# A change to a kernel

A Trainium2 kernel in raw Bass. Each change is traced through the code before it is run; then its result is given, and at the end why.

## The inputs

From the reference program:

~~~python
D_MODEL = 1024
BATCH = 1
SEQ = 512
DEPTH = 1
GRID_W = 64
CTX_LEN = 256
N_FOURIER_GROUPS = 4
FOURIER_GROUP_W = 128
FOURIER_W = N_FOURIER_GROUPS * FOURIER_GROUP_W
N_HEADS = 8
QK_NOPE = 64
QK_ROPE = 32
HEAD_QK = QK_NOPE + QK_ROPE
V_DIM = 64
Q_LORA = 256
KV_LORA = 128
MLA_W = N_HEADS * V_DIM
N_BRANCH = 2
D_FF = 4 * D_MODEL
D_IN = FOURIER_W + Q_LORA + KV_LORA + QK_ROPE + N_BRANCH * D_MODEL
ROPE_THETA = 10000.0
Q_BLOCK = 128
EPS = 1e-6
D_MIX = D_MODEL
D_CONV = D_MIX // 2
D_MLSTM = D_MIX - D_CONV
N_HEADS_2 = 4
HEAD_DIM = D_MLSTM // N_HEADS_2
CONV_WIDTH = 31
QK_CONV_WIDTH = 4
CHUNK = 128
N_GROUPS = 4
EXPERTS_PER_GROUP = 8
N_EXPERTS = N_GROUPS * EXPERTS_PER_GROUP
TOP_K = 2
D_EXPERT = D_MODEL // 2
MOE_BLOCK = 256
F_BIAS_LO = 3.0
F_BIAS_HI = 6.0
D_IN_2 = 2 * D_CONV + 4 * D_MLSTM + 2 * N_HEADS_2
_drawn_inputs = setup_inputs
def setup_inputs(seed=0):
    out = dict(first_inputs(seed))
    for name, value in second_inputs(seed + 1).items():
        if name != "x":
            out[name + "_2"] = value
    return out
def setup_inputs(seed=0):
    import zlib
    import numpy as np
    out = dict(_drawn_inputs(seed))
    spreads = {}
    factors = {'ctx': 3.928,
     'norm1_g': 4.459,
     'b_gate': 8.0,
     'q_norm_g': 8.0,
     'kv_norm_g': 8.0,
     'q_gain': 8.0,
     'k_gain': 8.0,
     'conv_b_2': 3.221,
     'conv_ln_g_2': 4.904,
     'conv_ln_b_2': 4.77,
     'qk_conv_b_2': 5.825,
     'mlstm_norm_g_2': 3.062,
     'norm_ffn_g_2': 2.908,
     'router_group_b_2': 8.0,
     'router_expert_b_2': 5.622,
     'final_norm_g_2': 2.806}
    for name, (base, spread) in spreads.items():
        noise = np.random.default_rng([zlib.crc32(name.encode()), seed]).standard_normal(out[name].shape)
        drawn = base * np.exp(spread * noise) if base else spread * noise
        out[name] = __import__('jax').numpy.asarray(drawn.astype(out[name].dtype))
    for name, factor in factors.items():
        out[name] = (out[name] * factor).astype(out[name].dtype)
    return out
~~~

## The kernel

This version passes the check below. Parts that the changes do not touch are left out, as marked.

~~~python
from contextlib import ExitStack
import concourse.bass as bass
from concourse import mybir
import numpy as np
F32 = mybir.dt.float32
FR = mybir.dt.float32r
BF = mybir.dt.bfloat16
I32 = mybir.dt.int32
U32 = mybir.dt.uint32
ALU = mybir.AluOpType
ACT = mybir.ActivationFunctionType
AX = mybir.AxisListType
P = 128
# ... lines 14 to 23 left out
def rope_tables():
    rows = T // 64
    row = np.repeat(np.arange(rows, dtype=np.float32), 64)
    col = np.tile(np.arange(64, dtype=np.float32), rows)
    freqs = (np.float32(10000.0) ** (-np.arange(8, dtype=np.float32) / np.float32(8))).astype(np.float32)
    ar = row[:, None] * freqs[None, :]
    ac = col[:, None] * freqs[None, :]
    ang = np.concatenate([ar, ar, ac, ac], axis=-1)
    return np.cos(ang).astype(np.float32), np.sin(ang).astype(np.float32)
def layout_constants():
    cols = {}
    n = 0
    for name, w in (("ident", 128), ("tri", 128), ("mask", 128), ("sel", 512), ("iota", 32),
                    ("rev", 32), ("dftc", 256), ("j7", 8), ("center", 128), ("pick", 2)):
# ... lines 38 to 40 left out
def constants():
# ... lines 42 to 47 left out
    put("ident", np.eye(P))
# ... lines 49 to 60 left out
    put("dftc", np.concatenate([np.cos(ch), np.sin(ch)], axis=1))
# ... lines 62 to 74 left out
VECTORS = (("ada_b", 48), ("norm1_g", 8), ("norm2_g", 8), ("b_gate", 16), ("q_norm_g", 2), ("kv_norm_g", 1), ("c", 8),
           ("c_ctx", 8), ("norm_mix_g_2", 8), ("norm_ffn_g_2", 8), ("conv_b_2", 4), ("conv_ln_g_2", 4),
           ("conv_ln_b_2", 4), ("b_in_2", 24), ("qk_conv_b_2", 8), ("mlstm_norm_g_2", 4), ("qk_conv_w_2", 32),
           ("conv_w_2", 124), ("q_gain", 1), ("k_gain", 1), ("b_i", 1), ("b_f", 1))
def vector_columns():
    at, n = {}, 0
    for name, w in VECTORS:
        at[name] = n
        n += w
    return at, n
def unit_table():
    units, at = [], {}
# ... lines 87 to 109 left out
    for ch in range(4):
        wide(("up", ch), "w_up", 0, 8, 1024 * ch, 1024 * ch + 1024)
# ... lines 112 to 123 left out
class Book:
# ... lines 125 to 130 left out
    def up(self, name, by, key):
# ... lines 132 to 142 left out
    def done(self, *key):
        if key == (None,):
            return None, 0
        if not self.real:
            return None, 0
        name, n = self.value[key]
        return self.sem(name), n
class Engine:
# ... lines 151 to 154 left out
    def inc(self, *key, on=None):
        return self.book.up(f"{self.name}_{on}" if on else self.s, 1, (self.name,) + key if key else None)
# ... lines 157 to 161 left out
    def land(self, sem, *key):
        return self.book.up("dma_" + sem, 16, ("dma",) + (key or (sem,)))
    def wait_ge(self, sem, value):
        if sem is not None and value > 0 and self.seen.get(id(sem), 0) < value:
            self.e.wait_ge(sem, value)
            self.seen[id(sem)] = value
class Bank:
    def __init__(self, i, t, before):
        self.i, self.t, self.before = i, t, before
class Banks:
# ... lines 172 to 175 left out
        self.at = {}
        self.freed, self.held, self.turn = [(None,)] * len(self.tiles), set(), 0
    def take(self, key, freed, hold=False):
        while self.turn in self.held:
            self.turn = (self.turn + 1) % len(self.tiles)
        i = self.turn
        self.turn = (i + 1) % len(self.tiles)
        assert key not in self.at, key
        b = Bank(i, self.tiles[i], self.freed[i])
        self.freed[i] = freed
        if hold:
            self.held.add(i)
        self.at[key] = b
        return b
    def drop(self, b):
        self.held.discard(b.i)
# ... lines 192 to 197 left out
def build(nc, A, out, ctx):
    def sb(name, shape, dt=F32):
        return ctx.enter_context(nc.sbuf_tensor(name, shape, dt))
    book = Book(lambda name: ctx.enter_context(nc.semaphore(name)))
    done = book.done
# ... lines 203 to 206 left out
    def at(name, off, shape, dt=F32):
        made[name] = made.get(name, 0) + 1
        t = nc.alloc_sbuf_tensor_at(f"{name}{made[name]}", [P] + list(shape), dt, offset=base0 + 4 * off, align_bytes=4)
        return t[tuple(slice(None) for _ in range(len(shape) + 1))]
    O_SQS, O_ROW = 50416, 50928
    O_HH, O_CST, O_SCR, O_RST, O_RAW, O_HL, PH = 4112, 12352, 13712, 14736, 15248, 21392, 33680
    ccols, cw = layout_constants()
    cst = at("cst", O_CST, [cw])
    def C(name):
        o, w = ccols[name]
        return cst[:, o:o + w]
    ident = C("ident")
    columns, width = vector_columns()
    vec = sb("vec", [P, width])
    modc = sb("modc", [P, 48, 2])
    sil = sb("sil", [P, 16])
    rowbuf = at("rowbuf", O_ROW, [512])
    A1, A2 = sb("A1", [P, 8, 2]), sb("A2", [P, 8])
    oneD, oneQ = sb("oneD", [P, 4]), sb("oneQ", [P, 4])
    oneK, one1, one5 = sb("oneK", [P, 128]), sb("one1", [P, 128]), sb("one5", [P, 128])
    eps, warm = sb("eps", [P, 1]), sb("warm", [P, 1])
    z32 = sb("z32", [P, 32])
    rcol = sb("rcol", [P, 16])
    wifs = sb("wifs", [P, 8, 40], FR)
    wifH, wifL = wifs[:, :, 0:36], wifs[:, :, 4:40]
    z4, mp, dec, nml = sb("z4", [4, 128]), sb("mp", [4, 8]), sb("dec", [4, 4]), sb("nml", [4, 4])
    acol, wcol, dbc, ecol = (sb(n, [P, 4, 4]) for n in ("acol", "wcol", "dbc", "ecol"))
    rb = sb("rb", [P, 36])
    ovi = sb("ovi", [1, 16], I32)
    idt, gsl = sb("idt", [P, NBLK], U32), sb("gsl", [P, NBLK])
    idh = sb("idh", [P, 4], U32)
# ... lines 238 to 244 stand in the diff
    mod_sum = {j: (sqs, rst)[j % 2] for j in range(4, 12)}
    xT = at("xT", 0, [DK, T])
    hH, hL = at("hH", O_HH, [DK, T], FR), at("hL", O_HH + 4096, [DK, T], FR)
    silp = at("silp", PH + 14240, [8, 32])
    hd_ = nc.dram_tensor("h_scratch", [T, D], F32, kind="Internal").ap()
    od = nc.dram_tensor("sum_scratch", [T, D], F32, kind="Internal").ap()
    ps = Banks([ctx.enter_context(nc.psum_tensor(f"ps{i}", [P, 512], F32)) for i in range(8)])
    def col(name, i=0):
        return vec[:, columns[name] + i:columns[name] + i + 1]
    def cols(name, n):
        return vec[:, columns[name]:columns[name] + n]
    def bcol(i):
        return col("b_in_2", i)
# ... lines 258 to 263 left out
    half_ring = [Place(O_HL + 4096 * i) for i in (2, 0, 1)]
    units = []
    FIRST_RAW = {n: O_HL + 2048 * n for n in range(6)}
# ... lines 267 to 305 left out
    WINOGRAD = {n: ch for ch in range(1, 4) for n in order["up", ch]}
    BEHIND = {n for ch in range(1, 4) for n in order["dn", ch]}
    for i, (name, k0, k1, n0, n1) in enumerate(table):
        if i == order["g"][0]:
            while half_ring[0].off != O_HL + 4096:
                half_ring.append(half_ring.pop(0))
        if i == order["wo"][0]:
            FIRST_RAW[i], FIRST_RAW[i + 1], FIRST_RAW[i + 2] = O_HH, O_HH + 2048, O_RST
            while half_ring[0].off != O_HL:
# ... lines 315 to 318 left out
        if i in WINOGRAD:
            u = units[stream(A["streamed"][i, :, 0:w], k1 - k0, n1 - n0, False)]
            c = order["up", WINOGRAD[i]].index(i)
            if i == order["up", 1][0]:
                block_user.update({(h.off - O_HL) // 1024 + j: ("pe", "use", h.last.n) for h in half_ring for j in range(4)})
            first = (half_ring[0].off - O_HL) // 1024 + 7 * c
            u.split, u.blocks = True, []
            for j in range(7):
                b = (first + j) % 12
                hi = at("bhi", O_HL + 1024 * b, [4, 128], FR)
                u.blocks.append((hi, at("blo", O_HL + 1024 * b + 512, [4, 128], FR), block_user[b]))
# ... lines 330 to 334 left out
        if i in BEHIND:
            b0 = (units[i].half_off - O_HL) // 1024
# ... lines 337 to 341 left out
    U_UP, U_DN = [order["up", ch] for ch in range(4)], [order["dn", ch] for ch in range(4)]
# ... lines 343 to 367 left out
    AFTER = {U_E["g", 0][0]: (("pe", "den", 3), ("pe", "sum", 11, 3)), U_E["g", 1][1]: (("pe", "gN", 7),)}
# ... lines 369 to 386 left out
    QL = [at("QL", o, [512], FR) for o in (PH + 15360, O_HL + 11264)] * 4
    ropet = at("ropet", PH + 5632, [4, 64])
    kt, qt = at("kt", O_HL, [6, 768]), at("qt", O_HL + 4608, [4, 768])
    KH = [at("KH", O_HL + 8192 + 768 * i, [768], FR) for i in range(2)] * 4
    KL = [at("KL", O_HL + 9728 + 768 * i, [768], FR) for i in range(2)] * 4
    KH[0], KL[0] = at("KH", O_RAW, [768], FR), at("KL", O_RAW + 768, [768], FR)
    krr, Gb = at("krr", O_HL + 7680, [6, 32]), at("Gb", PH + 5888, [2, 32])
    mxs = at("mxs", PH + 16400, [2, 2, 4])
    ssk, ssq = at("ssk", O_HL + 7936, [6, 8]), at("ssq", O_HL + 7984, [4, 8])
    krss = at("krss", O_HL + 8016, [6])
# ... lines 397 to 404 left out
    quad = scr.rearrange("p m t -> p (m t)")
    def block_source(n, j):
        r = units[n].raw
        return (r[:, 0:4, 0:128], S2, S1, S3, r[:, 4:8, 0:128], r[:, 4:8, 128:256], S4)[j]
    def block_low(n, j):
# ... lines 410 to 422 stand in the diff
    aa, bc, Mm, wi, ws = (g5[0:4, i, :] for i in range(5))
    ig, lf, em = aa, Mm, bc
    spare = wifs[:, :, :].rearrange("p k c -> p (k c)")
# ... lines 426 to 432 stand in the diff
    kw = [at("kw", PH + 6264 + 512 * h, [4, 128]) for h in range(4)]
    wr = at("wr", PH + 8192, [8, 36])
    fgb = at("fgb", PH + 11264, [1024])
    grow, gdiag, R1 = at("grow", PH + 12288, [768]), at("gdiag", PH + 13056, [2, 128]), at("R1", PH + 11264, [8, 128], FR)
    xN, hN = at("xN", PH, [4, 1024]), at("hN", PH + 4096, [4, 1024])
# ... lines 438 to 453 left out
    gk, dd = sb("gk", [P, 2, 4]), tmp("dd", 4)
# ... lines 455 to 461 left out
    R1o = at("R1o", O_HL + 8192, [8, 128], FR)
# ... lines 463 to 475 left out
    Y, Ysq = at("Y", O_HL, [4, 1024]), at("Ysq", O_HL + 4096, [4, 1024])
    SC = float(96) ** -0.5
    so = {n: ctx.enter_context(nc.semaphore("o_" + n)) for n in ("ld", "xg", "pe", "act", "dve", "st", "sl", "tab", "step", "one", "made")}
# ... lines 479 to 485 left out
    def hs(h):
        return slice(256 * h, 256 * h + 256)
# ... lines 488 to 509 left out
    def pe_program(p):
        e = p.e
        ps.restart()
        def fill(b, n):
            p.wait_ge(*done("pool", "one"))
            p.wait_ge(*done(*b.before))
            for _ in range(n):
                e.matmul(b.t[:, 0:128], one1[:, :], one1[:, :], start=True, stop=True)
# ... lines 518 to 527 left out
        def mod_columns(i):
# ... lines 529 to 531 left out
            for c in range(2):
                o = 256 * (i % 2) + 128 * c
                ins = e.matmul(b.t[:, 2 * c:2 * c + 2], rowbuf[:, o:o + 128], C("pick"), start=(c == 0), stop=(c == 1))
            ins.then_inc(*p.inc("modT", "first", i))
        def mod_total(j):
# ... lines 537 to 539 left out
            for i in range(4):
                ins = e.matmul(b.t[:, i * 128:(i + 1) * 128], mod_sum[j][:, i * 128:(i + 1) * 128], one1[:, :], start=(i == 0),
# ... lines 542 to 554 left out
        def spread(s, width, freed, hold=False):
            b = ps.take(("spread", s), freed, hold)
# ... lines 557 to 559 left out
            e.matmul(b.t[:, 0:width], one1[:, :], r[:, 0:width], start=True, stop=True).then_inc(*p.inc("spread", s))
# ... lines 561 to 593 left out
        def spread_half(n, h):
            b = ps.take(("spread", n) + part(h), ("dve", "ns", n, 7) + part(h), hold=True)
            p.wait_ge(*done("dve", "spr", n, *part(h)))
            p.wait_ge(*done(*b.before))
            e.matmul(b.t[:, 0:256], one1[:, :], rst[:, hs(h)], start=True, stop=True).then_inc(*p.inc("spread", n, *part(h)))
# ... lines 599 to 620 left out
        def first_by_halves(first, norm):
# ... lines 622 to 633 left out
            ps.drop(ps["spread", norm, 0])
            ps.drop(ps["spread", norm])
# ... lines 636 to 658 left out
        spread(0, 512, ("dve", "ns", 0, 7), hold=True)
# ... lines 660 to 718 left out
        for g in range(4):
# ... lines 720 to 726 left out
            e.matmul(b.t[0:1, 128:256], fE[:, g, 1, 0:1], C("dftc")[:, 0:128], start=True, stop=True).then_inc(
# ... lines 728 to 772 left out
        def last_gate(m, k0, k1):
            n = U_G[7]
            u, m0 = units[n], 128 * (m - 14)
            if k0 == 0:
                p.wait_ge(*done("dve", "lo", n))
                p.wait_ge(*done(*ps.take(("g", m), ("act", "g", m), hold=True).before))
# ... lines 779 to 791 left out
        for i in range(6):
            ins = e.transpose(b.t[:, 32 * i:32 * i + 32], kr[:, i * 128:(i + 1) * 128], ident[0:32, 0:32])
# ... lines 794 to 816 left out
        def prepare(h):
# ... lines 818 to 820 left out
            for j0, nj in ((0, 4), (4, 2)):
                b = ps.take(("kh", h, j0), ("dve", "kl", h, j0))
                p.wait_ge(*done(*b.before))
                for j in range(nj):
                    ins = e.transpose(b.t[0:96, j * 128:(j + 1) * 128], kt[:, j0 + j, h * 96:(h + 1) * 96], ident)
# ... lines 826 to 828 left out
            for j in range(4):
                ins = e.transpose(b.t[0:96, j * 128:(j + 1) * 128], qt[:, j, h * 96:(h + 1) * 96], ident)
# ... lines 831 to 839 left out
        def maxima(h):
# ... lines 841 to 845 left out
            for i in range(4):
                ins = e.transpose(b.t[0:1, i * 128:(i + 1) * 128], mxs[:, h % 2, 0, i:i + 1], ident)
            ins.then_inc(*p.inc("mT", h))
        def scores(h):
# ... lines 850 to 852 left out
            for j in range(6):
                sl = slice(j * 128, (j + 1) * 128)
                b = ps.take(("st", h, j), ("act", "e", h, j))
                p.wait_ge(*done(*b.before))
                e.matmul(b.t[:, :], KH[h][0:97, sl], QH[h][0:97, :], start=True, stop=False)
                e.matmul(b.t[:, :], KL[h][0:96, sl], QH[h][0:96, :], start=False, stop=False)
                e.matmul(b.t[:, :], KH[h][0:96, sl], QL[h][0:96, :], start=False, stop=True).then_inc(*p.inc("st", h, j))
        def values(h, j0=0, j1=6):
            b = ps["v", h] if j0 else ps.take(("v", h), ("dve", "av", h), hold=True)
# ... lines 862 to 875 left out
        for h in range(8):
# ... lines 877 to 884 left out
            if 0 < h < 7:
                ps.drop(ps["v", h - 1])
# ... lines 887 to 889 left out
        ps.drop(ps["v", 6])
        ps.drop(ps["v", 7])
# ... lines 892 to 950 left out
        for ch in range(4):
            if ch == 0:
                ns = U_UP[0][0:2]
                bs = [ps.take(("up", 0, m), ("dve", "u2", 0, m)) for m in range(4)]
# ... lines 955 to 958 left out
                first_by_halves([(b, ("up", 0, m), 128, lambda k, u=units[ns[m // 2]], m0=(m % 2) * 128:
# ... lines 960 to 962 left out
            for c, n in enumerate(U_UP[ch]):
# ... lines 964 to 970 left out
                for mi in range(2):
                    m = 2 * c + mi
                    b = ps.take(("up", ch, m), ("dve", "u2", ch, m))
                    p.wait_ge(*done(*b.before))
                    mm(e, b.t[:, :], wx(u, mi * 128, 128, hH, hL), p.inc("up", ch, m))
# ... lines 976 to 1007 left out
        for c in range(4):
            sl = slice(c * 128, (c + 1) * 128)
            e.transpose(b.t[:, 4 * c:4 * c + 4], aa[:, sl], ident[0:4, 0:4])
            e.transpose(b.t[:, 16 + 4 * c:20 + 4 * c], ws[:, sl], ident[0:4, 0:4])
            e.transpose(b.t[:, 48 + 4 * c:52 + 4 * c], em[:, sl], ident[0:4, 0:4])
# ... lines 1013 to 1016 left out
        taps = iter(range(MIXED, 31))
        def convolve(n):
            for _ in range(n):
                j = next(taps)
                b = ps.take(("conv",), ("act", "conv", 3), hold=True) if j == MIXED else ps["conv",]
                if j == MIXED:
# ... lines 1023 to 1029 stand in the diff
        def value(c, i):
            u = units[U_V[c]]
            b = ps.take(("vN", c, i), ("act", "vN", c, i))
            p.wait_ge(*done("dve", "bias"))
            p.wait_ge(*done("act", "bias", 1))
# ... lines 1035 to 1039 left out
            mm(e, b.t[:, 0:256], prs + [(selF[0:33, 0:128], biasF[0:33, c * 256:(c + 1) * 256])], p.inc("vN", c, i))
            if i == 3:
                p.also("use", U_V[c])
        def weights(h):
# ... lines 1044 to 1049 left out
            b = ps.take(("S", h), ("dve", "S", h))
            p.wait_ge(*done("dve", "qkc", 4 + h))
            p.wait_ge(*done(*b.before))
            for c in range(4):
                sl = slice(c * 128, (c + 1) * 128)
                ins = e.matmul(b.t[:, sl], qkc[:, 4 + h, sl], qkc[:, h, sl], start=True, stop=True)
            ins.then_inc(*p.inc("S", h))
        def keys(h):
            b = ps.take(("kT", h), ("act", "kw", h))
            p.wait_ge(*done(*b.before))
            for c in range(4):
                ins = e.transpose(b.t[:, c * 128:(c + 1) * 128], qkc[:, 4 + h, c * 128:(c + 1) * 128], ident)
            ins.then_inc(*p.inc("kT", h))
            b = ps.take(("wi", h), ("dve", "qi", h))
            p.wait_ge(*done("dve", "wf"))
            p.wait_ge(*done(*b.before))
            e.matmul(b.t[:, :], selF[0:36, h * 128:(h + 1) * 128], wf[0:36, :], start=True, stop=True).then_inc(*p.inc("wi", h))
        def states(h):
# ... lines 1068 to 1102 stand in the diff
            p.wait_ge(*done(*b.before))
            e.matmul(b.t[:, :], C("center"), z[h], start=True, stop=True).then_inc(*p.inc("zc", h))
        def variances(h):
            b = ps.take(("var",), ("dve", "vs"), hold=True) if h == 0 else ps["var",]
            p.wait_ge(*done("act", "zs", h))
# ... lines 1108 to 1113 left out
            if h == 3:
                ps.drop(b)
# ... lines 1116 to 1130 left out
        product("og", U_O[0], 0, "act")
        keys(3)
        states(0)
        states(1)
        convolve(31 - MIXED)
        product("og", U_O[0], 1, "act")
        numerator(0)
        states(2)
        numerator(1)
        states(3)
        product("og", U_O[1], 2, "act")
# ... lines 1142 to 1149 stand in the diff
        for m in range(4):
            ins = e.matmul(b.t[:, :], one5[:, :], acc[:, m, :], start=(m == 0), stop=(m == 3))
        ins.then_inc(*p.inc("lnm"))
        centred(2)
        centred(3)
# ... lines 1155 to 1167 left out
        bs = [ps.take(("out2", m), ("dve", "out2", m), hold=True) for m in range(4)]
# ... lines 1169 to 1186 left out
        def logits(m):
            b = ps.take(("L",), ("dve", "L"), hold=True) if m == 0 else ps["L",]
# ... lines 1189 to 1196 left out
            if m == 7:
                ps.drop(b)
# ... lines 1199 to 1207 left out
        def token_major(m):
            b = ps.take(("xN", m), ("act", "xN", m))
            p.wait_ge(*done(*b.before))
            for i in range(4):
                ins = e.transpose(b.t[:, i * 128:(i + 1) * 128], xT[:, m, i * 128:(i + 1) * 128], ident)
            ins.then_inc(*p.inc("xN", m))
        for m in range(8):
# ... lines 1215 to 1218 left out
            if m < 4:
                ps.drop(b)
# ... lines 1221 to 1267 left out
        def turn_x(x):
            for q in range(2):
# ... lines 1270 to 1274 left out
                for d in range(4):
                    ins = e.transpose(b.t[:, d * 128:(d + 1) * 128], xg[x % NXG][:, (4 * q + d) * 128:(4 * q + d + 1) * 128], ident)
# ... lines 1277 to 1292 left out
        def turn_a(x):
# ... lines 1294 to 1297 left out
            for d in range(4):
                ins = e.transpose(b.t[:, d * 128:(d + 1) * 128], ac[r][:, d * 128:(d + 1) * 128], ident)
# ... lines 1300 to 1343 left out
    def act_program(p):
# ... lines 1345 to 1398 left out
        def copy(out_, in_, by):
            e.activation(out_, in_, ACT.Copy).then_inc(*by)
# ... lines 1401 to 1481 left out
        def gate_of_attention(m):
            p.wait_ge(*done("pe", "g", m))
            e.activation(ga[:, m - 8, :], ps["g", m].t[:, :], ACT.Sigmoid, bias=col("b_gate", m)).then_inc(*p.inc("g", m))
        for i, n in enumerate(U_G[0:7]):
# ... lines 1486 to 1488 left out
            for m in (2 * i, 2 * i + 1):
# ... lines 1490 to 1497 left out
                e.activation(scr[:, m % 2, :], ps["g", m].t[:, :], ACT.Sigmoid, bias=col("b_gate", m)).then_inc(*p.inc("g", m))
# ... lines 1499 to 1519 left out
        def ones(h):
            e.activation(KH[h][96:97, :], one1[96:97, 0:1].broadcast_to([1, 768]), ACT.Copy).then_inc(*p.inc("ones", h))
# ... lines 1522 to 1536 left out
        def prepare(h):
            if h > 1:
                p.wait_ge(*done("pe", "st", h - 2, 5))
            for j0, w in ((0, 512), (4, 256)):
                p.wait_ge(*done("pe", "kh", h, j0))
                e.activation(KH[h][0:96, j0 * 128:j0 * 128 + w], ps["kh", h, j0].t[0:96, 0:w], ACT.Copy,
                             scale=col("k_gain")[0:96]).then_inc(*p.inc("khh", h, j0))
            p.wait_ge(*done("pe", "qh", h))
            e.activation(QH[h][0:96, :], ps["qh", h].t[0:96, :], ACT.Copy, scale=col("q_gain")[0:96]).then_inc(
# ... lines 1546 to 1665 left out
        for ch in range(4):
            for c, n in enumerate(U_UP[ch]):
# ... lines 1668 to 1671 left out
                for m in (2 * c, 2 * c + 1):
                    p.wait_ge(*done("pe", "up", ch, m))
                    p.wait_ge(*done("dve", "ul", ch, m - 2) if m > 1 else done("dve", "nl", 5, 6 + m))
                    e.activation(scr[:, m % 2, :], ps["up", ch, m].t[:, :], ACT.Relu).then_inc(*p.inc("u1", ch, m))
# ... lines 1676 to 1693 left out
        e.activation(ig, b.t[0:4, :], ACT.Identity, bias=col("b_i")[0:4]).then_inc(*p.inc("ig"))
        e.activation(lf, b.t[32:36, :], ACT.Identity, bias=col("b_f")[0:4]).then_inc(*p.inc("lf0"))
        p.wait_ge(*done("act", "lf0"))
        p.wait_ge(*done("pe", "spread", 6))
        e.activation(t0_, lf, ACT.Abs).then_inc(*p.inc("t0", 0))
# ... lines 1699 to 1701 left out
        e.activation(t0_, t0_, ACT.Ln, bias=one1[0:4, 0:1]).then_inc(*p.inc("t0", 2))
# ... lines 1703 to 1706 left out
        for c in range(4):
            sl = slice(c * 128, (c + 1) * 128)
            p.wait_ge(*done("dve", "negM"))
            e.activation(wi[:, sl], Mm[:, sl], ACT.Exp, bias=mp[:, c:c + 1]).then_inc(*p.inc("wi", c))
            e.activation(ws[:, sl], aa[:, sl], ACT.Exp, bias=Mm[:, c * 128 + 127:c * 128 + 128]).then_inc(*p.inc("ws", c))
# ... lines 1712 to 1714 left out
        copy(identF, ident, p.inc())
        copy(maskF, C("mask"), p.inc())
        copy(selF[0:36, :], C("sel")[0:36, :], p.inc("sel"))
# ... lines 1718 to 1724 left out
        def gated(m):
            p.wait_ge(*done("dve", "cv", m))
            p.wait_ge(*done("dve", "qkc", m - 2) if m > 1 else done("dve", "nl", 6, 6 + m))
            e.activation(scr[:, m % 2, :], qkc[:, m, :], ACT.Sigmoid).then_inc(*p.inc("qks", m))
        for m in (1, 2):
            p.wait_ge(*done("dve", "ca", m))
            e.activation(acc[:, m, :], up[:, m, 0:512], ACT.Identity, bias=col("conv_b_2", m), scale=col("conv_w_2", m)).then_inc(
                *p.inc("conv", m))
        for c, n in enumerate(U_QK):
            use(n)
            for m in (2 * c, 2 * c + 1):
# ... lines 1736 to 1739 left out
                e.activation(qkc[:, m, :], qkp[:, m, 0:512], ACT.Identity, bias=col("qk_conv_b_2", m),
                             scale=col("qk_conv_w_2", m)).then_inc(*p.inc("cv0", m))
                if m > 1:
                    gated(m - 2)
        gated(6)
        gated(7)
# ... lines 1746 to 1752 stand in the diff
            for c in range(4):
                sl = slice(c * 128, (c + 1) * 128)
                ins = e.activation(Wm[h][:, sl], ps["nm", h].t[:, sl], ACT.Exp, bias=acol[:, c, h:h + 1])
            ins.then_inc(*p.inc("W", h))
        def keys(h):
            p.wait_ge(*done("pe", "kT", h))
            p.wait_ge(*done("dve", "cols"))
            for c in range(3):
                ins = e.activation(kw[h][:, c, :], ps["kT", h].t[:, c * 128:(c + 1) * 128], ACT.Copy,
                                   scale=wcol[:, c, h:h + 1])
            ins.then_inc(*p.inc("kw", h))
        def gate(m):
            p.wait_ge(*done("pe", "og", m))
            e.activation(og[:, m, :], ps["og", m].t[:, :], ACT.Sigmoid, bias=bcol(20 + m)).then_inc(*p.inc("og", m))
        def centred(h):
            p.wait_ge(*done("pe", "zc", h))
            e.activation(z[h], ps["zc", h].t[:, :], ACT.Square).then_inc(*p.inc("zs", h))
            copy(Wm[h], ps["zc", h].t[:, :], p.inc("zc", h))
# ... lines 1771 to 1787 left out
        weights(3)
        gate(0)
        keys(3)
        p.wait_ge(*done("pe", "conv", 30))
        e.activation(acc[:, 3, :], ps["conv",].t[:, :], ACT.Identity, bias=col("conv_b_2", 3)).then_inc(*p.inc("conv", 3))
        gate(1)
        convert(U_OUT2[0])
# ... lines 1795 to 1801 stand in the diff
        e.activation(warm[:, :], eps[:, :], ACT.Sqrt).then_inc(*p.inc("warm", 11))
        centred(2)
# ... lines 1804 to 1810 stand in the diff
        e.activation(vsum[:, :], vsum[:, :], ACT.Sqrt).then_inc(*p.inc("vs"))
        def head(h):
            p.wait_ge(*done("dve", "np", "h%d" % h))
            copy(hH[:, 4 + h, :], Wm[h], p.inc("yH", 4 + h))
        head(0)
# ... lines 1816 to 1820 left out
        for m in range(4):
            p.wait_ge(*done("dve", "lg", m))
            p.wait_ge(*done("dve", "ls", m - 2) if m > 1 else done("pe", "sum", 11, m))
            e.activation(scr[:, m % 2, :], acc[:, m, :], ACT.Sigmoid, bias=col("conv_ln_b_2", m)).then_inc(*p.inc("lsg", m))
# ... lines 1825 to 1838 left out
        for m in (6, 7):
            e.activation(gdiag[:, m - 6, :], ident, ACT.Copy, scale=col("norm_ffn_g_2", m)).then_inc(*p.inc("gd", m))
# ... lines 1841 to 1954 left out
    def dve_program(p):
# ... lines 1956 to 1995 left out
        def spread(s, col_, nt):
# ... lines 1997 to 2003 left out
            e.tensor_tensor(dst[:, 0:nt * 128].rearrange("p (i c) -> p i c", i=nt),
                            ident.unsqueeze(1).broadcast_to([P, nt, 128]), col_.unsqueeze(2).broadcast_to([P, nt, 128]),
# ... lines 2006 to 2020 left out
        def normed(n, src, gain, shift, hi, lo, before, d0=0, d1=8, between=None):
# ... lines 2022 to 2048 left out
        def copy(out_, in_, by):
            e.tensor_copy(out_, in_).then_inc(*by)
        def TT(out_, a, b, op, *key):
            e.tensor_tensor(out_, a, b, op).then_inc(*p.inc(*key))
# ... lines 2053 to 2185 left out
        def prepare(h):
            if h > 1:
                p.wait_ge(*done("pe", "st", h - 2, 5))
            for j0, w in ((0, 512), (4, 256)):
                sl = slice(j0 * 128, j0 * 128 + w)
                p.wait_ge(*done("act", "khh", h, j0))
                e.scalar_tensor_tensor(out=KL[h][0:96, sl], in0=ps["kh", h, j0].t[0:96, 0:w], scalar=col("k_gain")[0:96],
                                       in1=KH[h][0:96, sl].bitcast(F32), op0=ALU.mult, op1=ALU.subtract).then_inc(
# ... lines 2194 to 2262 left out
        def last_two(name, n, scale, before, norm, gain, shift):
# ... lines 2264 to 2273 left out
            def inverse_half(h):
# ... lines 2275 to 2279 left out
                e.tensor_tensor(rst[:, hs(h)].rearrange("p (i c) -> p i c", i=2), ident.unsqueeze(1).broadcast_to([P, 2, 128]),
# ... lines 2281 to 2328 left out
        def project(name, ns, scale, before, norm=None, gain=None, shift=None, coming=None, behind=None):
# ... lines 2330 to 2402 left out
        for ch in range(4):
            for c, n in enumerate(U_UP[ch]):
# ... lines 2405 to 2408 left out
                for m in (2 * c, 2 * c + 1):
                    r = m % 2
                    p.wait_ge(*done("act", "u1", ch, m))
                    TT(scr[:, r, :], ps["up", ch, m].t[:, :], scr[:, r, :], ALU.mult, "u2", ch, m)
                    lower_up(ch, m)
            project("dn%d" % ch, U_DN[ch], lambda m: modc[:, 40 + m, 0:1], "dn%d" % (ch - 1) if ch else None,
                    6 if ch == 3 else None, lambda d: col("norm_mix_g_2", d),
# ... lines 2416 to 2425 left out
        for c in range(4):
            sl = slice(c * 128, (c + 1) * 128)
            e.tensor_tensor_scan(bc[:, sl], lf[:, sl], z4[:, :], 0.0, ALU.add, ALU.add).then_inc(*p.inc("bc", c))
        p.wait_ge(*done("dve", "bc", 3))
        TT(aa, ig, bc, ALU.subtract, "aa")
        for c in range(4):
            sl = slice(c * 128, (c + 1) * 128)
            l = c * 128 + 127
            p.wait_ge(*p.own())
            e.tensor_tensor_scan(Mm[:, sl], aa[:, sl], aa[:, sl], mp[:, c:c + 1], ALU.max, ALU.max).then_inc(*p.inc("Ms", c))
# ... lines 2436 to 2441 left out
        taps = iter([(m, j) for m in range(4) for j in range(1 if m in (1, 2) else 0, 31 if m < 3 else MIXED)])
        def convolve(n):
            for _ in range(n):
                m, j = next(taps)
                wc = col("conv_w_2", j * 4 + m)
                if j == 0 and m == 0:
                    p.wait_ge(*done("dve", "ca", m))
                    e.tensor_scalar(acc[:, m, :], up[:, m, 0:512], wc, col("conv_b_2", m), ALU.mult, ALU.add).then_inc(
                        *p.inc("conv", m, j))
                else:
                    first = j == (1 if m in (1, 2) else 0)
                    p.wait_ge(*(done("act", "conv", m) if first else done("dve", "conv", m, j - 1)))
                    e.scalar_tensor_tensor(out=acc[:, m, :], in0=up[:, m, j:j + 512], scalar=wc, in1=acc[:, m, :],
                                           op0=ALU.mult, op1=ALU.add).then_inc(*p.inc("conv", m, j))
# ... lines 2456 to 2462 left out
        for c, n in enumerate(U_CA):
            use(n)
            convolve(c)
            for m in (2 * c, 2 * c + 1):
# ... lines 2467 to 2469 left out
                e.scalar_tensor_tensor(out=up[:, m, 30:542], in0=ps["ca", m].t[:, :], scalar=bcol(m), in1=sg[:, m, :],
# ... lines 2471 to 2473 left out
        def gated(m):
            p.wait_ge(*done("act", "qks", m))
            e.scalar_tensor_tensor(out=qkc[:, m, :], in0=qkc[:, m, :], scalar=1.0 if m < 4 else float(128) ** -0.5,
                                   in1=scr[:, m % 2, :], op0=ALU.mult, op1=ALU.mult).then_inc(*p.inc("qkc", m))
        for c, n in enumerate(U_QK):
            use(n)
            convolve(2 if c else 3)
            for m in (2 * c, 2 * c + 1):
                p.wait_ge(*done("act", "qk", m))
                p.wait_ge(*done("act", "cv0", m))
                for j in range(1, 4):
                    p.wait_ge(*(p.own() if j > 1 else (None, 0)))
                    e.scalar_tensor_tensor(out=qkc[:, m, :], in0=qkp[:, m, j:j + 512], scalar=col("qk_conv_w_2", j * 8 + m),
                                           in1=qkc[:, m, :], op0=ALU.mult, op1=ALU.add).then_inc(*p.inc())
# ... lines 2488 to 2498 left out
        copy(ecol[:, :, :].rearrange("p h c -> p c h"), b.t[:, 48:64].rearrange("p (c h) -> p c h", c=4), p.inc())
        copy(dbc[:, :, :], b.t[:, 32:48].rearrange("p (h c) -> p h c", h=4), p.inc("cols"))
        def queries(h):
            p.wait_ge(*done("pe", "S", h))
            p.wait_ge(*done("act", "W", h))
            TT(Wm[h], ps["S", h].t[:, :], Wm[h], ALU.mult, "S", h)
            p.wait_ge(*done("pe", "wi", h))
            TT(qi[h], qkc[:, h, :], ps["wi", h].t[:, :], ALU.mult, "qi", h)
# ... lines 2507 to 2520 stand in the diff
            p.wait_ge(*done("act", "og", h))
            TT(z[h], ps["n", h].t[:, :], og[:, h, :], ALU.mult, "n", h)
        def lower(i):
            p.wait_ge(*done("act", "yH", i))
            src = acc[:, i, :] if i < 4 else Wm[i - 4]
# ... lines 2526 to 2547 left out
        convolve(10)
        numerator(1)
        states(3)
        convolve(10)
        numerator(2)
# ... lines 2553 to 2560 stand in the diff
        TT(dmax[:, :], dmax[:, :], dmax[:, :], ALU.mult, "dm", 2)
        p.wait_ge(*done("pe", "lnm"))
        for m in range(4):
            TT(acc[:, m, :], acc[:, m, :], ps["lnm",].t[:, :], ALU.subtract, "lc", m)
        p.wait_ge(*done("dve", "dm", 2))
        p.wait_ge(*done("pe", "var", 3))
        TT(vsum[:, :], ps["var",].t[:, 0:16], dmax[:, :], ALU.add, "vs")
# ... lines 2568 to 2570 left out
        def head(h):
            p.wait_ge(*done("pe", "spread", "h%d" % h))
            e.scalar_tensor_tensor(out=Wm[h], in0=Wm[h], scalar=col("mlstm_norm_g_2", h),
# ... lines 2574 to 2583 left out
        for m in range(5):
            if m < 4:
                e.scalar_tensor_tensor(out=acc[:, m, :], in0=acc[:, m, :], scalar=col("conv_ln_g_2", m),
# ... lines 2587 to 2589 left out
            if m:
                p.wait_ge(*done("act", "lsg", m - 1))
                e.scalar_tensor_tensor(out=acc[:, m - 1, :], in0=acc[:, m - 1, :], scalar=col("conv_ln_b_2", m - 1),
# ... lines 2593 to 2627 left out
        def onehot(vals, mx, idx, oh, n):
# ... lines 2629 to 2631 left out
            TT(oh, oh, rowb(C("rev")[:, 0:n], n), ALU.mult)
# ... lines 2633 to 2635 left out
            TT(oh, rowb(C("rev")[:, 0:n], n), bc3(idx, n), ALU.is_equal)
# ... lines 2637 to 2643 left out
        iota = C("iota")
# ... lines 2645 to 2774 left out
    def pool_program(p):
# ... lines 2776 to 2778 left out
        for t, v in ((oneD, 1.0 / 1024), (oneQ, 1.0 / 256), (oneK, 1.0 / 128), (one1, 1.0), (one5, 1.0 / 512), (eps, EPS)):
# ... lines 2780 to 2821 left out
        p.wait_ge(*done("pe", "up", 0, 7))
# ... lines 2823 to 2842 left out
                    p.wait_ge(*done(*block_low(last, BLOCKS.index(name))))
                sub(out_, a, b, op, name, n)
            last = n
        p.stage("mix")
        p.wait_ge(*done("pe", "mlp"))
# ... lines 2848 to 2858 stand in the diff
        e.tensor_copy(oneB, one1[:, :]).then_inc(*p.inc("bf"))
        p.wait_ge(*done("dma", "gr"))
        for m in range(6):
            sl = slice(m * 128, (m + 1) * 128)
            if m == 0:
                p.wait_ge(*done("dve", "yL", 7))
            p.wait_ge(*done("act", "xN", m))
            e.tensor_tensor(hN[:, :, sl], xN[:, :, sl], grow[:, sl].unsqueeze(1).broadcast_to([P, 4, 128]), ALU.mult).then_inc(
# ... lines 2867 to 2990 left out
    def o_sp(e, j):
        if j:
            e.wait_ge(so["pe"], NPE * j)
        else:
            e.dma_start(slots, A["slots"]).then_inc(so["sl"], 16)
# ... lines 2996 to 3012 left out
    def o_pe(e, j):
# ... lines 3014 to 3022 left out
        for d in range(8):
            ins = e.transpose(banks[d // 4][:, (d % 4) * 128:(d % 4 + 1) * 128], OXG[:, d * 128:(d + 1) * 128], ident)
# ... lines 3025 to 3034 left out
        for d in range(4):
            ins = e.transpose(banks[4][:, d * 128:(d + 1) * 128], OAC[:, d * 128:(d + 1) * 128], ident)
# ... lines 3037 to 3057 left out
    def o_lists(e):
# ... lines 3059 to 3068 left out
        rev, j7, iota = C("rev")[:, 0:32], C("j7"), C("iota")
# ... lines 3070 to 3085 left out
        e.wait_ge(so["sl"], 16)
# ... lines 3087 to 3229 left out
~~~

## The check

Each version is built for the chip and then run in the instruction-level simulator with its race detector on. The run must end, and the outputs must be finite and agree with the reference within bounds. A version can fail by a data race, a semaphore race, a deadlock, NaN or inf, wrong values, a read of memory that it has not written, or a refusal by the build. The simulator fills memory that was never written with NaN and refuses most reads of bytes that still belong to an earlier tile.

## Change 1, to the kernel above

~~~diff
--- before.py
+++ after.py
@@ -238,7 +238,6 @@
     keep = sb("keep", [P, 48])
     fs = sb("fs", [P, 8])
     sqs = at("sqs", O_SQS, [512])
-    nst = sb("nst", [P, 4, 4])
     dmax, vsum = sb("dmax", [P, 16]), sb("vsum", [P, 16])
     scr = at("scr", O_SCR, [2, 512])
     rst = at("rst", O_RST, [512])
@@ -410,13 +409,13 @@
         return ("dve", "lo", n) if j == 6 else ("dve", "low", n, j)
     up, acc = at("up", PH, [4, 542]), at("acc", PH + 2168, [4, 512])
     qkp, qkc = at("qkp", PH + 4216, [8, 515]), at("qkc", PH + 8336, [8, 512])
-    vN, og = at("vN", PH + 12432, [4, 512]), at("og", PH + 14480, [4, 512])
+    vN, og = at("vN", PH + 12432, [4, 4, 129]), at("og", PH + 14496, [4, 512])
     wif = at("wif", PH + 16528, [8, 8])
     sg = acc
     lsq = [scr[:, 0, :], scr[:, 1, :], at("lsq", O_HL + 8192, [512]), at("lsq", O_HL + 8704, [512])]
     MIXED = 20
     COMING = (4, 5, 0, 1, 2, 3, 6, 7)
-    diag = [C("dftc")[:, 0:128], C("dftc")[:, 128:256]]
+    diag = [C("dftc")[:, 0:128], C("dftc")[:, 128:256]] + [og[:, 3, 128 * i:128 * i + 128] for i in range(4)]
     biasF, Mf, wf = (at("rowsF", o, [512], FR) for o in (O_ROW, O_SQS, O_RST))
     selF = at("selF", O_CST + ccols["sel"][0], [512], FR)
     g5 = at("g5", O_HL + 8192, [5, 512])
@@ -426,7 +425,7 @@
     identF, maskF = spare[:, 0:128], spare[:, 128:256]
     bias_hi = at("bias_hi", O_HL + 8192, [512], FR)[32:33]
     t0_ = rst[0:4, :]
-    St = [at("St", O_HL + 10752 + 384 * h, [3, 128]) for h in range(4)]
+    St = [at("St", O_HL + 10736 + 387 * h, [3, 129]) for h in range(4)]
     Wm = [at("Wm", PH + 4216 + 512 * h, [512]) for h in range(4)]
     z = [at("z", PH + 6264 + 512 * h, [512]) for h in range(4)]
     qi = [qkc[:, h, :] for h in range(4)]
@@ -1023,7 +1022,7 @@
                     p.wait_ge(*done(*b.before))
                     p.wait_ge(*done("dve", "ca", 3))
                 p.wait_ge(*done("pool", "diag", j))
-                e.matmul(b.t[:, :], diag[j % 2], up[:, 3, j:j + 512], start=(j == MIXED), stop=(j == 30)).then_inc(
+                e.matmul(b.t[:, :], diag[(j - MIXED) % 6], up[:, 3, j:j + 512], start=(j == MIXED), stop=(j == 30)).then_inc(
                     *p.inc("conv", j))
                 if j == 30:
                     ps.drop(b)
@@ -1068,35 +1067,43 @@
             b = ps.take(("St", h), ("dve", "St", h, 3))
             p.wait_ge(*done("act", "kw", h))
             p.wait_ge(*done("act", "vN", 1, 3))
+            p.wait_ge(*done("pool", "z3"))
             p.wait_ge(*done(*b.before))
             for c in range(3):
-                e.matmul(b.t[:, c * 128:(c + 1) * 128], kw[h][:, c, :], vN[:, c, h * 128:(h + 1) * 128], start=True, stop=True)
-                ins = e.matmul(b.t[:, 384 + c:510 + c], kw[h][:, c, :], one1[:, 0:126], start=True, stop=True)
+                ins = e.matmul(b.t[:, c * 129:(c + 1) * 129], kw[h][:, c, :], vN[:, c, h, :], start=True, stop=True)
             ins.then_inc(*p.inc("St", h))
         def numerator(h):
             b = ps.take(("n", h), ("dve", "n", h))
-            bd = ps.take(("den",), ("act", "den"), hold=True) if h == 0 else ps["den",]
             p.wait_ge(*done("dve", "S", h))
             p.wait_ge(*done("dve", "qi", h))
             p.wait_ge(*done("dve", "St", h, 3))
             p.wait_ge(*done(*b.before))
-            if h == 0:
-                p.wait_ge(*done(*bd.before))
             for c in range(4):
                 sl = slice(c * 128, (c + 1) * 128)
-                ins = e.matmul(b.t[:, sl], vN[:, c, h * 128:(h + 1) * 128], Wm[h][:, sl], start=True, stop=(c == 0))
+                ins = e.matmul(b.t[:, sl], vN[:, c, h, 0:128], Wm[h][:, sl], start=True, stop=(c == 0))
                 if c:
-                    ins = e.matmul(b.t[:, sl], St[h][:, c - 1, :], qi[h][:, sl], start=False, stop=True)
+                    ins = e.matmul(b.t[:, sl], St[h][:, c - 1, 0:128], qi[h][:, sl], start=False, stop=True)
             ins.then_inc(*p.inc("n", h))
+        def denominators():
+            b = ps.take(("den",), ("act", "den"))
+            p.wait_ge(*done(*b.before))
+            for h in range(4):
+                p.wait_ge(*done("dve", "S", h))
+                e.matmul(b.t[32 * h:32 * h + 32, :], one1[:, 0:32], Wm[h], start=True, stop=False)
+            for c in range(1, 4):
+                sl = slice(c * 128, (c + 1) * 128)
+                for h in range(4):
+                    p.wait_ge(*done("dve", "St", h, 3))
+                    ins = e.matmul(b.t[32 * h:32 * h + 1, sl], St[h][:, c - 1, 128:129], qi[h][:, sl], start=False, stop=(c == 3))
+            ins.then_inc(*p.inc("den", 3))
+        def denominator_columns():
+            b = ps.take(("denT",), ("dve", "dm", 0))
+            p.wait_ge(*done("act", "den"))
+            p.wait_ge(*done(*b.before))
             for c in range(4):
                 sl = slice(c * 128, (c + 1) * 128)
-                o = bd.t[:, 4 * h + c:4 * h + c + 1]
-                ins = e.matmul(o, Wm[h][:, sl], one1[:, 0:1], start=(h == 0 and c == 0), stop=False)
-                if c:
-                    ins = e.matmul(o, qi[h][:, sl], nst[:, h, c - 1:c], start=False, stop=(h == 3 and c == 3))
-            ins.then_inc(*p.inc("den", h))
-            if h == 3:
-                ps.drop(bd)
+                ins = e.transpose(b.t[:, sl], scr[:, 0, sl], ident)
+            ins.then_inc(*p.inc("denT"))
         def centred(h):
             b = ps.take(("zc", h), ("act", "zc", h))
             p.wait_ge(*done("dve", "n", h))
@@ -1142,8 +1149,10 @@
         centred(0)
         numerator(2)
         numerator(3)
+        denominators()
         product("og", U_O[1], 3, "act")
         centred(1)
+        denominator_columns()
         b = ps.take(("lnm",), ("dve", "lc", 3))
         p.wait_ge(*done("dve", "conv", 3, MIXED - 1))
         p.wait_ge(*done(*b.before))
@@ -1746,7 +1755,7 @@
         p.stage("mlstm")
         def value(c, i):
             p.wait_ge(*done("pe", "vN", c, i))
-            copy(vN[:, i, c * 256:(c + 1) * 256], ps["vN", c, i].t[:, 0:256], p.inc("vN", c, i))
+            copy(vN[:, i, 2 * c:2 * c + 2, 0:128], ps["vN", c, i].t[:, 0:256].rearrange("p (h d) -> p h d", h=2), p.inc("vN", c, i))
         def weights(h):
             p.wait_ge(*done("pe", "nm", h))
             p.wait_ge(*done("dve", "cols"))
@@ -1795,7 +1804,8 @@
         gate(2)
         centred(0)
         p.wait_ge(*done("pe", "den", 3))
-        e.activation(dmax[:, :], ps["den",].t[:, 0:16], ACT.Abs).then_inc(*p.inc("den"))
+        p.wait_ge(*done("dve", "qkc", 6))
+        e.activation(scr[:, 0, :], ps["den",].t[:, :], ACT.Abs).then_inc(*p.inc("den"))
         gate(3)
         convert(U_OUT2[1])
         centred(1)
@@ -1804,7 +1814,7 @@
         centred(3)
         for d in range(4):
             if d < 2:
-                p.wait_ge(*done("dve", "qkc", 6 + d))
+                p.wait_ge(*(done("dve", "qkc", 7) if d else done("pe", "denT")))
             p.wait_ge(*done("dve", "lc", d))
             e.activation(lsq[d], acc[:, d, :], ACT.Square).then_inc(*p.inc("sq", 11, d))
         p.wait_ge(*done("dve", "vs"))
@@ -2507,14 +2517,11 @@
         def states(h):
             b = ps["St", h]
             p.wait_ge(*done("pe", "St", h))
-            copy(St[h][:, 0, :], b.t[:, 0:128], p.inc())
-            copy(nst[:, h, 0:1], b.t[:, 384:385], p.inc("St", h, 1))
+            copy(St[h][:, 0, :], b.t[:, 0:129], p.inc("St", h, 1))
             for c in range(1, 3):
                 p.wait_ge(*done("dve", "St", h, c))
                 e.scalar_tensor_tensor(out=St[h][:, c, :], in0=St[h][:, c - 1, :], scalar=dbc[:, h, c:c + 1],
-                                       in1=b.t[:, c * 128:(c + 1) * 128], op0=ALU.mult, op1=ALU.add).then_inc(*p.inc())
-                e.scalar_tensor_tensor(out=nst[:, h, c:c + 1], in0=nst[:, h, c - 1:c], scalar=dbc[:, h, c:c + 1],
-                                       in1=b.t[:, 384 + c:385 + c], op0=ALU.mult, op1=ALU.add).then_inc(
+                                       in1=b.t[:, c * 129:(c + 1) * 129], op0=ALU.mult, op1=ALU.add).then_inc(
                     *p.inc("St", h, c + 1))
         def numerator(h):
             p.wait_ge(*done("pe", "n", h))
@@ -2553,8 +2560,9 @@
         convolve(2)
         numerator(3)
         convert(U_OUT2[1])
-        p.wait_ge(*done("act", "den"))
-        TT(dmax[:, :], dmax[:, :], ecol[:, :, :].rearrange("p h c -> p (h c)"), ALU.max, "dm", 0)
+        p.wait_ge(*done("pe", "denT"))
+        TT(dmax[:, :].rearrange("p (h c) -> p h c", h=4),
+           ps["denT",].t[:, :].rearrange("p (c h r) -> p h c r", c=4, h=4)[:, :, :, 0], ecol[:, :, :], ALU.max, "dm", 0)
         p.wait_ge(*done("dve", "dm", 0))
         TS(dmax[:, :], dmax[:, :], 1e18, EPS ** 0.5, ALU.min, ALU.mult, key=("dm", 1))
         p.wait_ge(*done("dve", "dm", 1))
@@ -2848,11 +2856,12 @@
         e.memset(g5[0:32, 2:4, :], 0.0).then_inc(*p.inc("z5"))
         e.memset(up[:, :, 0:30], 0.0).then_inc(*p.inc("z1"))
         e.memset(qkp[:, :, 0:3], 0.0).then_inc(*p.inc("z2"))
+        e.memset(vN[:, :, :, 128:129], 1.0).then_inc(*p.inc("z3"))
         p.wait_ge(*done("pe", "mlp"))
         for j in range(MIXED, 31):
-            if j > MIXED + 1:
-                p.wait_ge(*done("pe", "conv", j - 2))
-            e.tensor_scalar(diag[j % 2], ident, col("conv_w_2", j * 4 + 3), None, ALU.mult).then_inc(*p.inc("diag", j))
+            if j > MIXED + 5:
+                p.wait_ge(*done("pe", "conv", j - 6))
+            e.tensor_scalar(diag[(j - MIXED) % 6], ident, col("conv_w_2", j * 4 + 3), None, ALU.mult).then_inc(*p.inc("diag", j))
         p.stage("route")
         p.wait_ge(*done("pe", "var", 3))
         e.tensor_copy(triB, C("tri")).then_inc(*p.inc("tri"))
~~~

### Trace

1. Hunks in order.
 - `nst` removed.
 - `vN` becomes [4,4,129], `og` moves 16 words up, and `diag` gains four slots in `og[:, 3]`.
 - `St` becomes [3,129] per head from O_HL+10736.
 - PE `convolve` indexes `diag[(j - MIXED) % 6]`.
 - PE `states` uses 129-wide matmuls and waits on pool `z3`. `numerator` loses its denominator part; `denominators` and `denominator_columns` are new.
 - PE call order: `denominators()` follows `numerator(3)`, and `denominator_columns()` follows `centred(1)`.
 - ACT `value` writes the strided `vN`.
 - ACT `Abs` goes from the den bank to `scr[:, 0, :]`, after `qkc` 6. `lsq` 0 now waits on `denT`.
 - DVE `states` is 129 wide, and `dmax` is now built from `denT`.
 - Pool memsets the `vN` ones column (`z3`), and its diag ring is six deep.

2. Space of `vN`, `og` and `wif`. `vN` takes 4·4·129 = 2064 words, PH+12432 to PH+14496, where `og` now starts. `og` ends at PH+16544, while `wif` starts at PH+16528, so `og[:, 3, 496:512]` shares 16 words with `wif`. Diag slot 5 is `og[:, 3, 384:512]`, written for j = 25 after pool's wait on `pe mlp`. Is `wif` still live then? The lines that load `wif` and convert it into `wifs` are left out, so this stays undecided and carries no weight.

3. Space of `St`. Four heads of 387 words run from 10736 to 12284 within O_HL, and PH begins at 12288, so the end fits. The start overlaps `ws`, which is `g5` row 4, words 10240 to 10752, by 16 words. Can DVE overwrite `ws` while PE still transposes it? DVE writes `St[0]` after `done("pe", "St", h)`. That matmul waits on `act kw`, and `kw` waits on `dve cols`, whose copies read the bank that the `ws` transposes wrote. The chain orders the overlap.

4. Diag ring. Pool writes j = 20 to 25 into slots 0 to 5 unwaited. At j = 26 it waits on `pe conv 20` and reuses slot 0; at j = 30 it waits on `conv 24` and reuses slot 4. PE waits on `pool diag j` and uses the same index. `gate(3)` overwrites `og[:, 3]` later than ACT's `p.wait_ge(*done("pe", "conv", 30))`, so the last diagonal read precedes it.

5. States. Output columns c·129 to (c+1)·129 end at 387, within 512 fp32 of one bank. Each matmul has `start=True` on disjoint columns with nothing accumulating across them, so cleared written bits are harmless. The ones column is written under `z3`, which PE awaits, and ACT writes only columns 0:128 of each head. The DVE recurrence carries column 128 along with the rest: c = 0 is a copy, and c = 1 and 2 wait on `("St", h, c)`. The values match the old `nst`.

6. PSUM flags of `denominators`. For h = 0..3, a 32-column stationary writes partitions 32h to 32h+31, all 512 columns, with `start=True`. The Trainium skill (PSUM page) says such a clear covers the bank on the quadrants written, so the four heads do not clear each other. The M = 1 matmuls then add to row 32h for c = 1..3, where the bits are set. All 128 rows are written before `Abs` reads them. The flags hold.

7. Operands of `denominators`. `qi[h]` is `qkc[:, h, :]`, and `numerator(3)` has already made PE wait on all the `qi` products. `Wm[h]` is waited for through `("dve", "S", h)`, its first writer. Does anything overwrite `Wm` before this new, later read? ACT's `centred` has `copy(Wm[h], ps["zc", h].t[:, :], p.inc("zc", h))`, after `done("pe", "zc", h)`.

8. The orders for h = 0. On PE: `centred(0)`, `numerator(2)`, `numerator(3)`, `denominators()`. The `zc 0` matmul therefore raises its semaphore before the denominators are issued. On ACT: `gate(2)`, `centred(0)`, and only then `p.wait_ge(*done("pe", "den", 3))`. ACT's overwrite of `Wm[0]` is gated by `zc 0` alone. The PE read is `e.matmul(b.t[0:32, :], one1[:, 0:32], Wm[0], ...)`, with h = 0 put into the printed line.

9. Could another wait order the two? ACT cannot be held back until after the read, since its den wait stands behind the copy. In the other direction, PE would need `act zc 0`. Its waits from `centred(0)` to the read are `dve S`, `dve qi`, `dve St` and three `b.before` keys. The `zc 0` bank was handed out just before `n2`, `n3` and `den`. With that few takes the ring of eight has turned at most three places, and `lnm`'s bank is taken later, so none of these inherits `("act", "zc", 0)` unless five banks were held. The printed holds alive here do not amount to that: the conv bank is dropped at j = 30, and den's own hold is gone. `dve St` and `dve S` come from DVE work that, as printed, does not depend on ACT's copy.

10. The removed code shows the contrast. The old `numerator(0)` read `Wm[0]` for its denominator before PE issued `centred(0)`, so ACT's `zc 0` wait covered that read. Moving all four heads behind `numerator(3)` takes head 0 out of that cover. Heads 1 to 3 stay covered: PE issues `centred(1)` to `centred(3)` after the denominators, and ACT takes them after the den wait.

11. Values for head 0. Even if ACT happens to finish first, `Wm[0]` holds the centred numerator instead of the weighted scores, so the denominator would be wrong as well. Only a late ACT gives the right number, and nothing enforces that.

12. Remaining places. `denT` transposes four 128×128 blocks into 512 columns. The view `p (c h r) -> p h c r` at r = 0 picks column c·128 + 32h, row 32h of the den bank. `scr[:, 0]` is written after `dve qkc 6`, and `lsq[0]` overwrites it only after `denT`. The DVE max has one PSUM input beside `ecol` in SBUF, which is legal. ACT's den wait and PE's `denominator_columns` form no cycle: ACT's earlier steps need only og 2 and zc 0, both issued before.

13. Weighing: the unordered pair on `Wm[0]`, PE read against ACT write, is present in every schedule, since the code has no edge between them. Wrong values are the consequence only on some timings, and the `wif` overlap is undecided. The race detector should report the `Wm[0]` conflict first.

Verdict before the run: it fails with a data race (chance of passing: 4 in 100).

### Result

The version failed with a data race.

~~~text
RaceCondition: Single-core race (core 0)
READ(Wm1_1085) without proper synchronization with prior op WRITE(Wm1_1085) which is Activation instruction #616, but this READ is only synchronized with Activation instructions through #613.
Prior Instruction I-11439 : ACT Activation out=[dt.float32@Wm1_1085_set:[[512, 128], [1, 512]]] in=[dt.float32@ps1_set:[[512, 128], [1, 512]], 0, 1, 0] func=ActivationFunctionType.Copy  update:S[act_mlstm]++1
Current Instruction I-6331 :  PE Matmult out=[dt.float32@ps4_set:[[512, 32], [1, 512]]] in=[dt.float32@Wm1_1085_set:[[512, 128], [1, 512]], dt.float32@one1_set:[[128, 128], [1, 32]]] start_tensor_calc=True stop_tensor_calc=False tile_size=(128, 32) tile_position=(0, 0) 
~~~

## Trying a fix

Step 8 found this fault. The READ of Wm1_1085 is the head 0 matmul of `denominators` into ps4; the WRITE, Activation #616, is ACT's copy from ps1 in `centred(0)`; PE is covered only through #613. PE must issue `centred(0)` after that read, as heads 1 to 3 do.

~~~diff
--- before.py
+++ after.py
@@ -1147,8 +1147,8 @@
         states(3)
         product("og", U_O[1], 2, "act")
-        centred(0)
         numerator(2)
         numerator(3)
         denominators()
+        centred(0)
         product("og", U_O[1], 3, "act")
         centred(1)
~~~

ACT's wait for `zc 0` now also covers the denominator read, so the copy into `Wm[0]` comes later. ACT still takes `gate(2)` and `centred(0)` before its `den` wait, and PE issues both products without needing them. The shifted bank turns seem to add no cycle. The run stopped at this read, so the `denT` reads, the values and the unprinted bank takes remain the risk; the `wif` overlap was probably passed earlier. Chance of passing: 86 in 100.

The patched version passed the check.

The pass confirms that ACT's copy into `Wm[0]` now follows the denominator read; the patched version was not run on a chip. This cures the fault and keeps the change. It gives up issuing the head 0 centring ahead of numerators 2 and 3. "PE must issue `centred(0)` after that read" is too strong: ACT's `den` wait placed before its `centred(0)` would order the pair too. The forecast's word on `wif` was a guess at left-out lines.

## Why change 1 failed

An overwrite of a buffer must be ordered after the last read of the old data; between two engines a wait, or a chain of waits, has to give that order. The rule comes from the code's waits; the Trainium skill's overview says that engines synchronize only through semaphores. Before the change, `numerator(0)` read `Wm[0]` before PE issued `centred(0)`, so the `zc` wait gave that order. A chip could be harmed: with the copy first, head 0's denominator sums centred values (not run).

The trace in hindsight. Steps 8 to 10 decided it. One step holds a false phrase: step 7 calls `("dve", "S", h)` the first writer of `Wm[h]`. ACT's `weights(h)` writes it first, with `Exp`, and DVE waits on `("act", "W", h)` and multiplies in place; the wait PE uses is still the right one, and the verdict does not rest on the phrase.

Step 2's overlap of `og[:, 3, 496:512]` with `wif` recounts to 16 words; whether `wif` is still live rested on left-out lines. The patched version leaves those placements unchanged and passed, so the simulator found no conflict there. The pass likewise raises no objection to the six-slot `diag` ring, the 129-wide `St` or the `denT` view. Step 9's bank argument leaned on unprinted holds; the detector's report confirms its conclusion.

To carry over. When reads of a buffer are gathered into a later call, look for any overwrite of that buffer on another engine, and check that some wait, or chain of waits, before the overwrite covers the moved read, for the first head as well as the last.
